# SBUF layout reordered, and a block of extra matmuls with varied operand forms appended to the tensor engine's program

A Trainium2 kernel in raw Bass, reviewed for correctness before it was run.

## The reference

~~~python
import math
import jax, jax.numpy as jnp
from jax import lax
import numpy as np
D_MODEL = 2048
BATCH = 1
SEQ = 256
DEPTH = 1
MIX_WIDTH = D_MODEL
ATT_HEADS = 8
ATT_HEAD_DIM = (MIX_WIDTH // 2) // ATT_HEADS
ATT_WIDTH = ATT_HEADS * ATT_HEAD_DIM
DILATED_CONFIGS = ((128, 1), (512, 4), (2048, 16))
RET_HEADS = 8
RET_V_DIM = (MIX_WIDTH - ATT_WIDTH) // RET_HEADS
RET_K_DIM = RET_V_DIM // 2
RET_QK_WIDTH = RET_HEADS * RET_K_DIM
RET_WIDTH = RET_HEADS * RET_V_DIM
RET_CHUNK = 128
IN_WIDTHS = (ATT_WIDTH, ATT_WIDTH, ATT_WIDTH, RET_QK_WIDTH, RET_QK_WIDTH, RET_WIDTH, RET_WIDTH)
IN_WIDTH = sum(IN_WIDTHS)
IN_SPLITS = tuple(int(i) for i in np.cumsum(IN_WIDTHS)[:-1])
D_FF = ((8 * D_MODEL // 3 + 255) // 256) * 256
N_ADA = 9
EPS = 1e-6
kernel_name = 'hybrid_dilated_attn_retention_macaron_adaln'
def _rmsnorm(x, g):
    xf = x.astype(jnp.float32)
    y = xf * lax.rsqrt(jnp.mean(xf * xf, axis=-1, keepdims=True) + EPS)
    return (y * g.astype(jnp.float32)).astype(x.dtype)
def _modulate(h, shift, scale):
    return h * (1.0 + scale) + shift
def _swiglu(h, w_gate, w_up, w_down):
    return (jax.nn.silu(h @ w_gate) * (h @ w_up)) @ w_down
def _dilated_branch(q, k, v, window, dilation):
    b, s, h, dh = q.shape
    blk = window // dilation
    span = blk * dilation
    s_pad = -(-s // span) * span
    nb = s_pad // span
    pad = ((0, 0), (0, s_pad - s), (0, 0), (0, 0))
    def split(t):
        return jnp.pad(t, pad).reshape(b, nb, blk, dilation, h, dh)
    def with_prev(t):
        prev = jnp.pad(t, ((0, 0), (1, 0), (0, 0), (0, 0), (0, 0), (0, 0)))[:, :-1]
        return jnp.concatenate([prev, t], axis=2)
    qb = split(q)
    kk = with_prev(split(k))
    vv = with_prev(split(v))
    scores = jnp.einsum('bnqrhd,bnkrhd->bnrhqk', qb, kk).astype(jnp.float32) * (dh ** -0.5)
    qi = jnp.arange(blk)[:, None]
    kj = jnp.arange(2 * blk)[None, :]
    dist = qi + blk - kj
    band = (dist >= 0) & (dist <= blk)
    valid = band[None] & ((jnp.arange(nb)[:, None, None] > 0) | (kj >= blk)[None])
    scores = jnp.where(valid[:, None, None], scores, -jnp.inf)
    m = jnp.max(scores, axis=-1, keepdims=True)
    p = jnp.exp(scores - m)
    den = jnp.sum(p, axis=-1)
    o = jnp.einsum('bnrhqk,bnkrhd->bnqrhd', p, vv.astype(jnp.float32))
    o = o / jnp.transpose(den, (0, 1, 4, 2, 3))[..., None]
    lse = jnp.transpose(m[..., 0] + jnp.log(den), (0, 1, 4, 2, 3))
    o = o.reshape(b, s_pad, h, dh)[:, :s]
    lse = lse.reshape(b, s_pad, h)[:, :s]
    return o, lse
def _dilated_attention(q, k, v):
    outs, lses = [], []
    for window, dilation in DILATED_CONFIGS:
        o, lse = _dilated_branch(q, k, v, window, dilation)
        outs.append(o)
        lses.append(lse)
    w = jax.nn.softmax(jnp.stack(lses, axis=0), axis=0)
    return jnp.sum(w[..., None] * jnp.stack(outs, axis=0), axis=0)
def _rotate_every_two(t):
    t1 = t[..., ::2]
    t2 = t[..., 1::2]
    return jnp.stack([-t2, t1], axis=-1).reshape(t.shape)
def _retention(q, k, v, g):
    b, s, h, dk = q.shape
    dv = v.shape[-1]
    pos = jnp.arange(s, dtype=jnp.float32)
    angle = jnp.repeat(1.0 / (10000.0 ** jnp.linspace(0.0, 1.0, dk // 2, dtype=jnp.float32)), 2)
    theta = pos[:, None] * angle[None, :]
    cos = jnp.cos(theta)[None, :, None, :]
    sin = jnp.sin(theta)[None, :, None, :]
    q = q.astype(jnp.float32)
    k = k.astype(jnp.float32) * (dk ** -0.5)
    v = v.astype(jnp.float32)
    q = q * cos + _rotate_every_two(q) * sin
    k = k * cos + _rotate_every_two(k) * sin
    log_g = jnp.log(1.0 - 2.0 ** (-5.0 - jnp.arange(h, dtype=jnp.float32)))
    C = RET_CHUNK
    n = s // C
    qc = q.reshape(b, n, C, h, dk)
    kc = k.reshape(b, n, C, h, dk)
    vc = v.reshape(b, n, C, h, dv)
    idx = jnp.arange(C, dtype=jnp.float32)
    diff = idx[:, None] - idx[None, :]
    decay = jnp.where(diff[None] >= 0, jnp.exp(jnp.maximum(diff, 0.0)[None] * log_g[:, None, None]), 0.0)
    intra = jnp.einsum('bnihd,bnjhd->bnhij', qc, kc) * decay[None, None]
    intra = jnp.einsum('bnhij,bnjhe->bnihe', intra, vc)
    zeta = jnp.exp((C - 1.0 - idx)[None, :] * log_g[:, None])
    kv = jnp.einsum('bnjhd,bnjhe,hj->nbhde', kc, vc, zeta)
    g_chunk = jnp.exp(C * log_g)[None, :, None, None]
    def step(state, kv_c):
        return g_chunk * state + kv_c, state
    _, r_prev = lax.scan(step, jnp.zeros((b, h, dk, dv), jnp.float32), kv)
    xi = jnp.exp((idx + 1.0)[:, None] * log_g[None, :])
    cross = jnp.einsum('bnihd,nbhde->bnihe', qc, r_prev) * xi[None, None, :, :, None]
    o = (intra + cross).reshape(b, s, h, dv)
    mu = jnp.mean(o, axis=-1, keepdims=True)
    var = jnp.mean(jnp.square(o - mu), axis=-1, keepdims=True)
    o = ((o - mu) * lax.rsqrt(var + EPS)).reshape(b, s, h * dv)
    return o * jax.nn.silu(g.astype(jnp.float32))
def _token_mix(h, w_in, w_out):
    b, s, _ = h.shape
    proj = h @ w_in
    aq, ak, av, rq, rk, rv, rg = jnp.split(proj, IN_SPLITS, axis=-1)
    att = _dilated_attention(aq.reshape(b, s, ATT_HEADS, ATT_HEAD_DIM),
                             ak.reshape(b, s, ATT_HEADS, ATT_HEAD_DIM),
                             av.reshape(b, s, ATT_HEADS, ATT_HEAD_DIM)).reshape(b, s, ATT_WIDTH)
    ret = _retention(rq.reshape(b, s, RET_HEADS, RET_K_DIM),
                     rk.reshape(b, s, RET_HEADS, RET_K_DIM),
                     rv.reshape(b, s, RET_HEADS, RET_V_DIM), rg)
    y = jnp.concatenate([att, ret], axis=-1).astype(h.dtype)
    return y @ w_out
def setup_inputs(seed: int = 0) -> dict:
    key = jax.random.key(seed)
    ks = jax.random.split(key, 16)
    D = D_MODEL
    f32 = jnp.float32
    def nrm(k, shape, scale):
        return jax.random.normal(k, shape, f32) * scale
    def gain(k):
        return 1.0 + 0.01 * jax.random.normal(k, (DEPTH, D), f32)
    return {
        'x': jax.random.normal(ks[0], (BATCH, SEQ, D), f32),
        'c': jax.random.normal(ks[1], (BATCH, D), f32),
        'w_ada': nrm(ks[2], (DEPTH, D, N_ADA * D), 0.5 * D ** -0.5),
        'b_ada': nrm(ks[3], (DEPTH, N_ADA * D), 0.01),
        'g_ffn1': gain(ks[4]),
        'w1_gate': nrm(ks[5], (DEPTH, D, D_FF), D ** -0.5),
        'w1_up': nrm(ks[6], (DEPTH, D, D_FF), D ** -0.5),
        'w1_down': nrm(ks[7], (DEPTH, D_FF, D), D_FF ** -0.5),
        'g_mix': gain(ks[8]),
        'w_in': nrm(ks[9], (DEPTH, D, IN_WIDTH), D ** -0.5),
        'w_out': nrm(ks[10], (DEPTH, MIX_WIDTH, D), MIX_WIDTH ** -0.5),
        'g_ffn2': gain(ks[11]),
        'w2_gate': nrm(ks[12], (DEPTH, D, D_FF), D ** -0.5),
        'w2_up': nrm(ks[13], (DEPTH, D, D_FF), D ** -0.5),
        'w2_down': nrm(ks[14], (DEPTH, D_FF, D), D_FF ** -0.5),
        'g_final': 1.0 + 0.01 * jax.random.normal(ks[15], (D,), f32),
    }
def reference(x, c, w_ada, b_ada, g_ffn1, w1_gate, w1_up, w1_down, g_mix, w_in, w_out,
              g_ffn2, w2_gate, w2_up, w2_down, g_final):
    b = x.shape[0]
    for l in range(DEPTH):
        ada = (jax.nn.silu(c) @ w_ada[l] + b_ada[l]).reshape(b, N_ADA, 1, D_MODEL)
        sh1, sc1, gt1, sh2, sc2, gt2, sh3, sc3, gt3 = [ada[:, i] for i in range(N_ADA)]
        h = _modulate(_rmsnorm(x, g_ffn1[l]), sh1, sc1)
        x = x + 0.5 * gt1 * _swiglu(h, w1_gate[l], w1_up[l], w1_down[l])
        h = _modulate(_rmsnorm(x, g_mix[l]), sh2, sc2)
        x = x + gt2 * _token_mix(h, w_in[l], w_out[l])
        h = _modulate(_rmsnorm(x, g_ffn2[l]), sh3, sc3)
        x = x + 0.5 * gt3 * _swiglu(h, w2_gate[l], w2_up[l], w2_down[l])
    return _rmsnorm(x, g_final)
_drawn_inputs = setup_inputs
def setup_inputs(seed=0):
    import zlib
    import numpy as np
    out = dict(_drawn_inputs(seed))
    spreads = {}
    factors = {'b_ada': 5.944, 'g_ffn1': 8.0, 'g_mix': 8.0, 'g_ffn2': 8.0, 'g_final': 5.49}
    for name, (base, spread) in spreads.items():
        noise = np.random.default_rng([zlib.crc32(name.encode()), seed]).standard_normal(out[name].shape)
        drawn = base * np.exp(spread * noise) if base else spread * noise
        out[name] = __import__('jax').numpy.asarray(drawn.astype(out[name].dtype))
    for name, factor in factors.items():
        out[name] = (out[name] * factor).astype(out[name].dtype)
    return out
~~~

## The kernel before

This version passed the check below.

Parts that the change does not touch are left out, as marked.

~~~python
from contextlib import ExitStack
import numpy as np
import concourse.bass as bass
import concourse.mybir as mybir
F32 = mybir.dt.float32
F32R = mybir.dt.float32r
BF16 = mybir.dt.bfloat16
ALU = mybir.AluOpType
ACT = mybir.ActivationFunctionType
AX = mybir.AxisListType
P = 128
T = 256
D = 2048
DT = D // P
FF = 5632
GW = 512
NT = GW // P
KC = 2
CH = KC * GW
RING = 4
HEADS = 8
DK = 64
MIX_IN = 6144
EPS = 1e-6
ATT_SCALE = 128 ** -0.5
RET_SCALE = DK ** -0.5
NEG = -1.0e30
BODIES = FF // GW
FA = 6
EARLY = 4
LATE = 2
SLICES = DT // KC
SET = 4
GATES = (2, 5, 8)
AQ, AK, AV, RQ, RK, RV, RG = 0, 8, 16, 24, 28, 32, 40
class Group:
    def __init__(self, kind, n, side, chunks, ahead=None, tile0=0, column=0, parted=0, early_side=None):
        self.kind, self.n, self.side, self.chunks, self.count = kind, n, side, list(chunks), len(chunks)
        self.first, self.last = self.chunks[0], self.chunks[-1]
        self.ahead, self.tile0, self.column = ahead, tile0, column
        self.parted, self.early_side = parted, early_side
GATE, UP, DOWN, IN, OUT = "gate", "up", "down", "in", "out"
# ... lines 43 to 48 left out
STEPS = early_steps()
def plan():
    groups, held = [], {}
    numbers = {GATE: 0, UP: 0, DOWN: 0, IN: 0, OUT: 0}
    def add(kind, side, count, first, tile0=0, column=0, early=(), early_side=None):
        g = Group(kind, numbers[kind], side, [*early, *range(first, first + count)], held.get(side), tile0, column,
                  len(early), early_side)
        numbers[kind] += 1
# ... lines 57 to 90 left out
GROUPS, MARKS = plan()
WHOLE, PARTED, LATER = GROUPS[:SET], GROUPS[SET:3 * SET], GROUPS[SET:]
ASIDE = sorted(PARTED, key=lambda g: g.chunks[g.parted - 1])
OPEN_END = len(STEPS)
OPEN_W = OPEN_END - 4
CHUNKS = MARKS["end"]
NORM_AT = {1: MARKS["in"] - 1, 2: MARKS["ffn2"] - 1, 3: CHUNKS - 1}
TAIL = 4
WARM = 20
QUARTERS = ((0, 0), (0, 1), (1, 0), (1, 1), (0, 2), (1, 2), (0, 3), (1, 3))
UNITS = ((0, 0, 2), (0, 2, 2), (0, 4, 4), (1, 0, 2), (1, 2, 2), (1, 4, 4), (0, 8, 4), (1, 8, 4), (0, 12, 4), (1, 12, 4))
NU = len(UNITS)
FREED = {q: max(i for i, (t, k, _) in enumerate(UNITS) if QUARTERS.index((t, k // 4)) == q - 4) + 1 for q in range(4, 8)}
QK_AT = [MARKS["in"] + c for c in (24, 29, 33, 41)]
HEADS_FROM = MARKS["in"] + 36
ROT_AT = (MARKS["in"] + 57, MARKS["in"] + 64)
RET_FROM = MARKS["in"] + 75
PAIRS = HEADS // 2
ADA_ORDER = ([16 * v + k for s in range(SLICES) for v in (1, 0) for k in (2 * s, 2 * s + 1)]
             + [16 * v + k for v in (2, 4, 3, 5, 7, 6, 8) for k in range(DT)])
ADA_PACE = ((OPEN_W + 2, 0), (MARKS["in"] - 8, 82), (MARKS["in"] + 6, 82), (MARKS["in"] + 33, 91),
            (MARKS["out"], 91), (MARKS["out"] + 20, 96), (MARKS["ffn2"] + 10, 96), (MARKS["ffn2"] + 78, 112))
TURN_AT, MOVE_AT = [], []
# ... lines 114 to 122 left out
ADA_AT = ada_chunks()
ADA_EARLY = SLICES * 4
LOW_UNTIL = PARTED[5].last - 8
ADA_LOW = sum(at <= LOW_UNTIL for at in ADA_AT)
def vector_done(v):
    return ADA_AT[max(i for i, m in enumerate(ADA_ORDER) if m // DT == v) - ADA_EARLY]
def schedule():
    table = {}
# ... lines 131 to 157 left out
    for g in GROUPS:
# ... lines 159 to 170 left out
        else:
            n = next((n for n, c in NORM_AT.items() if c - 4 * g.count < e <= c), None)
            if e not in NORM_AT.values():
                put(e, ("residual", res))
# ... lines 175 to 203 left out
    for p in range(PAIRS):
        put(RET_FROM + 3 * p, ("ret_scores", p))
        put(RET_FROM + 3 * p + 3, ("ret_out", p))
        put(RET_FROM + 3 * p + 4, ("stats", p))
    put(RET_FROM + 8, ("std", 0))
    for h in range(4):
        put(RET_FROM + 10 + h, ("norm_o", h))
    put(RET_FROM + 14, ("std", 1), ("silu_g", 0))
    for p in range(2):
        put(RET_FROM + 15 + p, ("gated", 2 * p), ("gated", 2 * p + 1))
        put(RET_FROM + 17, ("turn_y", p))
        put(RET_FROM + 17 + p, ("split_ret", p))
    for h in range(4, 8):
        put(RET_FROM + 14 + h // 2, ("norm_o", h))
    for p in range(2, 4):
        put(RET_FROM + 21, *([("silu_g", 1)] if p == 2 else []), ("gated", 2 * p), ("gated", 2 * p + 1))
        put(RET_FROM + 24, ("turn_y", p), ("split_ret", p))
    return table
SCHEDULE = schedule()
def ring():
    extra = {NORM_AT[n] + 1 + i: RING + i for n in (1, 2) for i in range(2)}
    slot, before, user, turn = [], [], {}, 0
    for c in range(CHUNKS):
        if c in extra:
            at = extra[c]
        else:
            at, turn = turn % RING, turn + 1
        slot.append(at)
        before.append(user.get(at))
        user[at] = c
    return slot, before
SLOT, BEFORE = ring()
def opening():
    order = [("ada", 0), ("inverse", 0), ("ada", 1), ("ada", 2), ("ada", 3), ("scale", 0), ("w", 0), ("low", 0)]
    order += [("w", 1), ("ada", 4), ("w", 2), ("ada", 5), ("w", 3), ("ada", 6), ("w", 4), ("w", 5), ("ada", 7), ("scale", 1)]
    i, pending = 8, 1
    first, last = 6, OPEN_W - 2
    for c in range(first, OPEN_W):
        order.append(("w", c))
        if pending is not None:
            order.append(("low", pending))
            pending = None
        while i < ADA_EARLY and (c - first) * (ADA_EARLY - 8) >= (i - 7) * (last - first):
            order.append(("ada", i))
            i += 1
            if i % 4 == 0:
                pending = i // 4 - 1
                order.append(("scale", pending))
    return order
OPENING = opening()
def ada_done(c):
    return ADA_EARLY + sum(at <= c for at in ADA_AT)
TABLE = [("ident", P), ("eps", 2), ("cos", T), ("sin", T), ("mask", 3 * P), ("count", 3 * P), ("decay", HEADS * T)]
EARLY_COLS = sum(n for _, n in TABLE[:2])
def tables():
    i = np.arange(P)
    part = {"ident": np.eye(P), "eps": np.full((P, 2), EPS)}
    angle = np.repeat(np.float32(1.0) / (np.float32(10000.0) ** np.linspace(0, 1, DK // 2, dtype=np.float32)), 2)
    at = np.arange(T, dtype=np.float32).reshape(2, P).T[:, :, None]
    theta = (at * angle[i % DK][None, None, :]).astype(np.float32).astype(np.float64)
    sign = np.where(i % 2 == 0, -1.0, 1.0)
    part["cos"], part["sin"] = np.cos(theta).reshape(P, T), (np.sin(theta) * sign).reshape(P, T)
    dist = np.concatenate([i[:, None] - i[None, :], i[:, None] + P - i[None, :], i[:, None] - i[None, :]], 1)
    count = sum(((dist >= 0) & (dist <= window) & (dist % dilation == 0)).astype(float)
                for window, dilation in ((128, 1), (512, 4), (2048, 16)))
    part["mask"], part["count"] = np.where(count > 0, 0.0, NEG), count
    far = np.arange(T)[None, :] - i[:, None]
    log_g = np.log(1.0 - 2.0 ** (-5.0 - np.arange(HEADS)))
    part["decay"] = np.concatenate(
        [np.where(far >= 0, np.exp(np.maximum(far, 0) * lg) * RET_SCALE, 0.0) for lg in log_g], 1)
    return np.concatenate([part[n] for n, _ in TABLE], 1).astype(np.float32)
def build(nc, x_in, c_in, w_ada, b_ada, gains_in, g_final, w_all, table_in_hbm, out_t):
    with ExitStack() as ctx:
        def sb(name, shape, dt=F32):
            return ctx.enter_context(nc.sbuf_tensor(name, shape, dt))
        def sem(name):
            return ctx.enter_context(nc.semaphore(name))
        gate_hbm = nc.dram_tensor("gate_rows", (3, D), F32).ap()
        HID_BYTES = FA * NT * 2 * T * 4
        assert HID_BYTES == (MIX_IN // P) * T * 4 == EARLY * D * 4 + DT * T * 4
        whi = sb("w_hi", [P, RING, CH], F32R)
        wlo = sb("w_lo", [P, RING, CH], F32R)
        xsp = sb("x_split", [P, DT, 2 * T], F32R)
        low = (nc.sbuf_base + 31) // 32 * 32
        sb("stationary", [P, HID_BYTES // 4])
        xs = sb("residual", [P, 2, D])
        raw = sb("w_raw", [P, RING, CH])
        s0 = sb("scratch0", [P, 2 * GW])
        s1 = sb("scratch1", [P, 2 * GW])
        alone_at = (nc.sbuf_base + 31) // 32 * 32
        s2 = sb("scratch2", [P, 2 * GW])
        s3 = sb("scratch3", [P, 2 * GW])
        tab = sb("table", [P, table_in_hbm.shape[1]])
        ada = sb("ada", [P, 9 * DT])
        gain = sb("gains", [P, 3, DT])
        scl = sb("mod_scale", [P, DT])
        c_col = sb("cond_col", [P, DT])
        c_row = sb("cond_row", [P, D])
        gate_row = sb("gate_row", [P, D])
        gate_col = sb("gate_col", [P, DT])
        ssq = sb("sum_squares", [P, 2, 4])
        total = sb("total_squares", [P, 2])
        part = sb("part_mean", [P, 2])
        warm = sb("warm", [P, 4])
        root = sb("root", [P, 2])
        rinv = sb("inverse_root", [P, 2])
        end_sum = sb("end_squares", [P, 1])
        var = sb("var", [P, 3, 2 * HEADS])
        mv = sb("mean_var", [P, 2 * HEADS, 2])
        stats = sb("stats", [P, 4, 6])
        mx = sb("score_max", [P, 2, 2])
        nmx = sb("neg_max", [P, 2, 2])
        den = sb("den", [P, 2, 2])
        rden = sb("rden", [P, 2, 2])
        late_at = (nc.sbuf_usable_end - LATE * D * 4) // 512 * 512
        assert nc.sbuf_base <= late_at, (nc.sbuf_base, late_at)
        araw = nc.alloc_sbuf_tensor_at("ada_raw", [P, LATE, D], F32, offset=late_at)
        whx = nc.alloc_sbuf_tensor_at("w_hi_ahead", [P, 2, CH], F32R, offset=late_at)
        wlx = nc.alloc_sbuf_tensor_at("w_lo_ahead", [P, 2, CH], F32R, offset=late_at + 2 * CH * 4)
        hid = nc.alloc_sbuf_tensor_at("hidden", [P, FA, 2, NT * T], F32R, offset=low)
        hid_plain = nc.alloc_sbuf_tensor_at("hidden_plain", [P, FA, 2, NT * T], F32, offset=low)
        proj = nc.alloc_sbuf_tensor_at("projections", [P, MIX_IN // P, T], F32, offset=low)
        proj_r = nc.alloc_sbuf_tensor_at("projections_split", [P, MIX_IN // P, T], F32R, offset=low)
        ada_early = nc.alloc_sbuf_tensor_at("ada_early", [P, EARLY, D], F32, offset=low)
        xnt = nc.alloc_sbuf_tensor_at("x_turned", [P, DT, T], F32, offset=low + EARLY * D * 4)
        ada_low = nc.alloc_sbuf_tensor_at("ada_raw_low", [P, LATE, D], F32, offset=low + EARLY * D * 4)
        lone = nc.alloc_sbuf_tensor_at("queries_alone", [P, PAIRS, 2, T], F32, offset=alone_at)
        ps = ctx.enter_context(nc.psum_tensor("banks", [P, 8, 512], F32))
        tb, at = {}, 0
        for name, n in TABLE:
            tb[name] = tab[:, at:at + n]
            at += n
        ident, eps, cos, sin = tb["ident"], tb["eps"], tb["cos"], tb["sin"]
        mask, count = tb["mask"], tb["count"]
        junk = s0[:, :].bitcast(BF16)
        c_in_sem = sem("c_in")
        ident_in = sem("ident_in")
        const_in = sem("const_in")
        c_col_ready = sem("c_col_ready")
        c_turned = sem("c_turned")
        set_aside = sem("set_aside")
        restored = sem("restored")
        table_in = sem("table_in")
        final_in = sem("final_in")
        x_in_sem = [sem(f"x_in{t}") for t in range(2)]
        raw_in = [sem(f"raw_in{i}") for i in range(RING)]
        early_in = [sem(f"early_in{i}") for i in range(EARLY)]
        ada_in = [sem(f"ada_in{i}") for i in range(LATE)]
        c_ready = sem("c_ready")
        hi_ready = sem("hi_ready")
        lo_ready = sem("lo_ready")
        w_free = sem("w_free")
        ada_step = sem("ada_step")
        gate_ready = sem("gate_ready")
        gate_out = sem("gate_out")
        gate_in = sem("gate_in")
        silu_ready = sem("silu_ready")
        hid_f32 = sem("hid_f32")
        hid_moved = sem("hid_moved")
        hid_turned = sem("hid_turned")
        hid_hi = sem("hid_hi")
        hid_ready = sem("hid_ready")
        in_kept = sem("in_kept")
        res_free = sem("res_free")
        res_step = sem("res_step")
# ... lines 369 to 435 left out
        def w_parts(c):
            at = SLOT[c]
            return (whi[:, at, :], wlo[:, at, :]) if at < RING else (whx[:, at - RING, :], wlx[:, at - RING, :])
        def unit_count(m):
            return SLICES + NU * (m[0] - 1) + m[1] + 1
# ... lines 441 to 444 left out
        def turned(u):
            t, k, count = UNITS[u]
            return ps[:, 4 + QUARTERS.index((t, k // 4)) % 4, k % 4 * P:(k % 4 + count) * P]
        def plain_unit(u):
            t, k, count = UNITS[u]
            at = 512 * (QUARTERS.index((t, k // 4)) % 2) + k % 4 * P
            return s3[:, at:at + count * P]
        def last_before(n, u):
            quarter = QUARTERS.index((UNITS[u][0], UNITS[u][1] // 4)) - 2
# ... lines 454 to 473 left out
        RES_GROUPS = [g for g in GROUPS if g.kind in (DOWN, OUT)]
        IN_GROUPS = [g for g in GROUPS if g.kind == IN]
        @block.sync
        def _(sp):
            def w_chunk(c):
                if c >= RING:
                    sp.wait_ge(lo_ready, c - RING + 1)
                sp.dma_start(raw[:, c % RING, :], w_all[c]).then_inc(raw_in[c % RING], 16)
            def early_tile(i):
                if i >= EARLY:
# ... lines 484 to 496 left out
            def gate_store(layer):
                sp.wait_ge(gate_ready, layer + 1)
                sp.dma_start(gate_hbm[layer].rearrange("(p j) -> p j", j=DT), gate_col[:, :]).then_inc(gate_out, 16)
            def gate_load(layer):
                sp.wait_ge(gate_out, 16 * layer + 16)
# ... lines 502 to 531 left out
            for c in range(OPEN_W, CHUNKS):
# ... lines 533 to 544 left out
                if c == CHUNKS - 60:
                    sp.wait_ge(ada_step, 9 * DT)
                    sp.dma_start(c_row[:, :], g_final.to_broadcast([P, D])).then_inc(final_in, 16)
            for t in range(2):
                for q, made, count in ((2, out_dve, 1), (0, out_act, 1), (3, out_dve, 2), (1, out_act, 2)):
                    if (t, q) != (1, 1):
                        sp.wait_ge(made, 2 * t + count)
                        sp.dma_start(out_t[:, t, GW * q:GW * q + GW], xs[:, t, GW * q:GW * q + GW]).then_inc(out_stored, 16)
            sp.wait_ge(out_stored, 128)
        @block.scalar
        def _(act):
            def w_hi(c):
                act.wait_ge(raw_in[c % RING], 16 * (c // RING + 1))
                if BEFORE[c] is not None:
                    act.wait_ge(w_free, BEFORE[c] + 1)
                if SLOT[c] >= RING:
                    act.wait_ge(ada_step, ada_done(c))
                nc.scalar.copy(w_parts(c)[0], raw[:, c % RING, :]).then_inc(hi_ready, 1)
            def set_group_aside(g):
                act.wait_ge(w_free, g.chunks[g.parted - 1] + 1)
# ... lines 565 to 636 left out
            def modulate_first(j):
# ... lines 638 to 648 left out
                act.wait_ge(mod_f32, j + 1)
                nc.scalar.copy(xsp[:, 2 * j:2 * j + 2, 0:T], plain(j).rearrange("p (n t) -> p n t", t=T)).then_inc(mod_hi, 1)
            def modulate(m):
                n, u = m
# ... lines 653 to 656 left out
                for i in range(tiles):
                    k = k0 + i
                    ins = nc.scalar.activation(plain_unit(u)[:, i * P:i * P + P], turned(u)[:, i * P:i * P + P], ACT.Identity,
                                               scale=scl[:, k:k + 1], bias=ada[:, 3 * n * DT + k:3 * n * DT + k + 1])
                ins.then_inc(mod_f32, 1)
            def final(t):
# ... lines 663 to 713 left out
            def ret_hi(p):
                act.wait_ge(y_turned, p + 1)
                nc.scalar.copy(y_pair(p)[0], by_tile(y_bank(p), 2)).then_inc(y_hi, 1)
            stage = {"silu": silu, "restore": restore, "move_hid": lambda m: move_hid(*m), "hid_hi": hid_high, "in_keep": in_keep, "squares": squares, "root": take_root,
                     "tail_squares": tail_squares, "warm_root": warm_root, "final": final, "mod": modulate, "move_qk": lambda m: move_qk(*m), "move_ret": lambda m: move_ret(*m), "exp": exp, "turn_p": keep_p, "split_att": att_hi,
                     "ret_out": keep_o, "std": std, "silu_g": silu_g, "split_ret": ret_hi}
            nc.scalar.dma_start(tab[:, 0:EARLY_COLS], table_in_hbm[:, 0:EARLY_COLS]).then_inc(ident_in, 16)
# ... lines 721 to 751 left out
            for kind, n in OPENING:
                if kind == "scale" and n > 0:
                    pending = n
                elif kind == "w" and n >= RING:
                    for g in ASIDE:
                        if g.chunks[g.parted - 1] == n - RING:
                            set_group_aside(g)
                    w_hi(n)
                    if pending is not None:
                        modulate_first(pending)
                        pending = None
            for c in range(OPEN_W - RING, CHUNKS):
                if c + RING < CHUNKS:
                    w_hi(c + RING)
                for name, n in SCHEDULE.get(c, ()):
                    if name in stage:
                        stage[name](n)
        @block.vector
        def _(dve):
# ... lines 771 to 775 left out
            def w_lo(c):
                dve.wait_ge(hi_ready, c + 1)
                hi, lo = w_parts(c)
                nc.vector.tensor_tensor(lo, raw[:, c % RING, :], hi.bitcast(F32), ALU.subtract).then_inc(lo_ready, 1)
            def ada_tile(i):
                if i < ADA_EARLY:
# ... lines 782 to 791 left out
            def set_gate(layer):
                v = GATES[layer]
                dve.wait_ge(ada_step, max(i for i, m in enumerate(ADA_ORDER) if m // DT == v) + 1)
                if layer > 0:
                    dve.wait_ge(gate_out, 16 * layer)
                nc.vector.tensor_scalar(gate_col[:, :], ada[:, v * DT:v * DT + DT], (0.5, 1.0, 0.5)[layer], None,
                                        ALU.mult).then_inc(gate_ready, 1)
            def mod_scale(n, tiles=slice(0, DT), done=None):
                v = 3 * n + 1
                dve.wait_ge(ada_step, max(i for i, m in enumerate(ADA_ORDER) if m // DT in (v, v - 1)) + 1 if n else done)
                nc.vector.scalar_tensor_tensor(out=scl[:, tiles], in0=ada[:, v * DT + tiles.start:v * DT + tiles.stop], scalar=1.0,
                                               in1=gain[:, n, tiles], op0=ALU.add, op1=ALU.mult).then_inc(scl_ready, 1)
            def product(b):
# ... lines 805 to 897 left out
            def low_first(j):
                pair = xsp[:, 2 * j:2 * j + 2, :]
                if j < 2:
                    dve.wait_ge(mod_f32, j + 1)
# ... lines 902 to 906 left out
            def split_x(m):
                t, k, tiles = UNITS[m[1]]
                y = plain_unit(m[1]).rearrange("p (n t) -> p n t", t=P)
                hi = xsp[:, k:k + tiles, t * P:t * P + P]
                lo = xsp[:, k:k + tiles, T + t * P:T + t * P + P]
                dve.wait_ge(mod_f32, unit_count(m))
                then(nc.vector.tensor_copy(hi, y))
# ... lines 914 to 933 left out
            def probs(h):
# ... lines 935 to 937 left out
                for b, cut in enumerate(cuts):
                    ins = nc.vector.tensor_tensor_reduce(e[:, cut], e[:, cut], count[:, cut], 1.0, 0.0, ALU.mult,
                                                         ALU.add, den[:, h % 2, b:b + 1])
                then(ins)
# ... lines 942 to 1019 left out
            for kind, n in OPENING:
# ... lines 1021 to 1029 left out
                else:
                    low_first(n)
            for c in range(OPEN_W - RING, CHUNKS):
                for name, n in SCHEDULE.get(c, ()):
                    if name in stage:
                        stage[name](n)
                if c + RING < CHUNKS:
                    w_lo(c + RING)
        @block.tensor
        def _(pe):
            def product_chunk(c, x, k0, bank, first, last, tokens=(0, 1), cols=slice(0, GW)):
                whole, rest = w_parts(c)
                for k in range(k0, k0 + KC):
                    at = (k - k0) * GW
                    hi, lo = whole[:, at:at + GW][:, cols], rest[:, at:at + GW][:, cols]
                    for t in tokens:
                        x_hi, x_lo = x(k, t)
                        o = ps[:, bank + t, cols]
                        nc.tensor.matmul(o, x_hi, hi, start=(first and k == k0), stop=False, skip_group_check=True)
                        nc.tensor.matmul(o, x_hi, lo, start=False, stop=False, skip_group_check=True)
                        ins = nc.tensor.matmul(o, x_lo, hi, start=False, stop=(last and k == k0 + KC - 1), skip_group_check=True)
                if 1 in tokens and cols.stop == GW:
                    ins.then_inc(w_free, 1)
                return ins
            def halves(x):
                return lambda k, t: (x[:, k, t * P:t * P + P], x[:, k, T + t * P:T + t * P + P])
            def hidden(k, t):
                at = (t * NT + k % NT) * P
# ... lines 1058 to 1070 left out
            def turn_x(j):
                pe.wait_ge(xn_ready, j // 2 + 1)
                x = scaled(j // 2)
                for k in (2 * j, 2 * j + 1):
                    for t in range(2):
                        ins = nc.tensor.transpose(ps[:, j, k % 2 * T + t * P:k % 2 * T + t * P + P],
                                                  x[:, t * GW + k % 4 * P:t * GW + k % 4 * P + P], ident)
                ins.then_inc(xt_done, 1)
            def turn_unit(n, u):
# ... lines 1080 to 1085 left out
                for i in range(tiles):
                    at = (k % 4 + i) * P
                    ins = nc.tensor.transpose(turned(u)[:, i * P:i * P + P], x[:, at:at + P], ident)
                ins.then_inc(xt_done, 1)
            def scores(h):
# ... lines 1091 to 1095 left out
                q, k = proj[:, AQ + h, :], proj[:, AK + h, :]
                nc.tensor.matmul(ps[:, 4, 0:P], q[:, 0:P], k[:, 0:P], start=True, stop=True)
                nc.tensor.matmul(ps[:, 4, P:3 * P], q[:, P:T], k, start=True, stop=True).then_inc(sc_done, 1)
            def turn_p(h):
                pe.wait_ge(p_ready, h + 1)
# ... lines 1101 to 1103 left out
                for b in range(3):
                    ins = nc.tensor.transpose(ps[:, 5, b * P:b * P + P], e[:, b * P:b * P + P], ident)
                ins.then_inc(pt_done, 1)
            def attend(h):
# ... lines 1108 to 1111 left out
                pt, v = att_buf(s1, h), proj[:, AV + h, :]
                nc.tensor.matmul(ps[:, 6, 0:T], v[:, 0:P], pt[:, 0:T], start=True, stop=False, skip_group_check=True)
                nc.tensor.matmul(ps[:, 6, P:T], v[:, P:T], pt[:, T:T + P], start=False, stop=True,
                                 skip_group_check=True).then_inc(ao_done, 1)
            def ret_scores(p):
                if p == 0:
# ... lines 1118 to 1122 left out
                q, k = lone[:, p, :, :], proj[:, RK + p, :]
                nc.tensor.matmul(ps[:, 4, :], k[:, 0:P], q.rearrange("p i t -> p (i t)"), start=True, stop=True)
                nc.tensor.matmul(ps[:, 7, 0:T].rearrange("p (i t) -> p i t", i=2), k[:, P:T], q[:, :, P:T], start=True,
                                 stop=True).then_inc(ra_done, 1)
            def ret_out(p):
                pe.wait_ge(ra_kept, p + 1)
# ... lines 1129 to 1131 left out
                else:
                    pe.wait_ge(ro_kept, p)
                for i in range(2):
                    a, later, v = decay_buf(p)[:, i * T:i * T + T], decay_buf(p)[:, 2 * T + i * P:2 * T + i * P + P], proj[:, RV + 2 * p + i, :]
                    o = ps[:, 5, i * T:i * T + T]
                    nc.tensor.matmul(o[:, 0:P], a[:, 0:P], v[:, 0:P], start=True, stop=True)
                    nc.tensor.matmul(o[:, P:T], a[:, P:T], v[:, 0:P], start=True, stop=False)
                    ins = nc.tensor.matmul(o[:, P:T], later, v[:, P:T], start=False, stop=True)
                ins.then_inc(ro_done, 1)
            def turn_y(p):
                pe.wait_ge(y_ret, 2 * p + 2)
                if p == 0:
                    pe.wait_ge(y_ready, HEADS)
                elif p == 1:
                    pe.wait_ge(ra_kept, PAIRS)
                else:
                    pe.wait_ge(y_ready, HEADS + p - 1)
                for i in range(2):
                    for t in range(2):
                        ins = nc.tensor.transpose(by_tile(y_bank(p), 2)[:, i, t * P:t * P + P],
                                                  proj[:, RG + 2 * p + i, t * P:t * P + P], ident)
                ins.then_inc(y_turned, 1)
            stage = {"scores": scores, "turn_p": turn_p,
                     "attend": attend, "ret_scores": ret_scores, "ret_out": ret_out, "turn_y": turn_y}
            def operand(g, i):
                if g in WHOLE or g in PARTED:
                    pe.wait_ge(mod_ready, i + 1)
                elif g.kind == DOWN:
                    if g.column == 0 and i % 2 == 0:
                        before = RES_GROUPS.index(g) // 4
                        done = (0, FA, None, BODIES, BODIES + FA)[before]
                        pe.wait_ge(hid_ready, done + i // 2 + 1)
                    return hidden
                elif g.kind == OUT:
                    if g.column == 0:
                        pe.wait_ge(y_ready, 2 * i + 2 if i < 4 else HEADS + i - 3)
                    return mixed
                return halves(xsp)
            def chunk(g, i):
                c, side, begins = g.chunks[i], g.side, i == 0
                if i < g.parted:
                    side = g.early_side
                if g in PARTED and i == g.parted:
                    pe.wait_ge(restored, PARTED.index(g) + 1)
                elif begins and c < SET:
                    pe.wait_ge(xt_kept, 2 * side + 2)
                elif begins and c < OPEN_END:
                    pe.wait_ge(set_aside, max(n for n, a in enumerate(ASIDE) if a.early_side == side and a.chunks[a.parted - 1] < c) + 1)
                elif begins:
                    banks_free(g.ahead)
                pe.wait_ge(lo_ready, c + 1)
                product_chunk(c, operand(g, i), KC * i, 2 * side, begins, i == g.count - 1)
                for name, n in SCHEDULE.get(c, ()):
                    if name in stage:
                        stage[name](n)
            def tail(g, n):
                for t, cols in [(0, slice(0, GW)), *([(1, c) for c in END_CUTS] if n == 3 else [(1, slice(0, GW))])]:
                    for i in range(g.count - TAIL, g.count):
                        if t == 0:
                            pe.wait_ge(lo_ready, g.chunks[i] + 1)
                        if t == 1 and i == g.count - 1 and n < 3:
                            for u in range(3):
                                turn_unit(n, u)
                        apart = cols.start > 0
                        ins = product_chunk(g.first + i, hidden if g.kind == DOWN else mixed, KC * i,
                                            END_BANK if apart else 2 * g.side, apart and i == g.count - TAIL,
                                            i == g.count - 1, (t,), cols)
                    if t == 0 or cols.stop < GW:
                        ins.then_inc(half_done, 1)
            def head(g, n):
                banks_free(g.ahead)
                for t in range(2):
                    for i in range(TAIL):
                        if t == 0:
                            pe.wait_ge(lo_ready, g.first + i + 1)
                        if (t, 2 * i) in [unit[:2] for unit in UNITS]:
                            pe.wait_ge(mod_ready, unit_count((n, [unit[:2] for unit in UNITS].index((t, 2 * i)))))
                        product_chunk(g.first + i, halves(xsp), KC * i, 2 * g.side, i == 0, False, (t,))
                        for u in ({2: (3, 4), 3: (5,)} if t == 0 else {0: (6,), 1: (7,), 2: (8,), 3: (9,)}).get(i, ()):
                            turn_unit(n, u)
            pe.wait_ge(ident_in, 16)
            pe.wait_ge(c_col_ready, 1)
            for k in range(DT):
                ins = nc.tensor.transpose(ps[:, 4 + k // 4, k % 4 * P:k % 4 * P + P], c_col[:, k:k + 1].to_broadcast([P, P]), ident)
                if k % 8 == 7:
                    ins.then_inc(c_turned, 1)
            for j in range(6):
                turn_x(j)
            pe.wait_ge(c_ready, 2)
            for i in range(WARM):
                nc.tensor.transpose(ps[:, 7, 0:P], ident, ident)
            for c, (g, i) in enumerate(STEPS):
                chunk(GROUPS[g], i)
                if c == 0:
                    turn_x(6)
                    turn_x(7)
            norm = 0
            for g in LATER:
                start, end = g.parted, g.count
                if g.first - 1 in (NORM_AT[1], NORM_AT[2]):
                    norm += 1
                    head(g, norm)
                    start = TAIL
                if g.last in NORM_AT.values():
                    end -= TAIL
                for i in range(start, end):
                    if start == TAIL and i % 2 == 0:
                        pe.wait_ge(mod_ready, unit_count((norm, 7 if i == TAIL else NU - 1)))
                    chunk(g, i)
                if end < g.count:
                    tail(g, norm + 1)
END_CUTS = (slice(0, GW // 2), slice(GW // 2, GW))
END_BANK = 4
RES_AT = {1: 4, 2: 8, 3: 16}
TAIL_NUMBER = {7: 1, 11: 2, 19: 3}
def chunks(w):
    k, n = w.shape
    return w.reshape(k // (KC * P), KC, P, n // GW, GW).transpose(3, 0, 2, 1, 4).reshape(n // GW, k // (KC * P), P, CH)
def columns(v):
    return np.ascontiguousarray(v.reshape(-1, P).T)
def weights_in_order(w1_gate, w1_up, w1_down, w_in, w_out, w2_gate, w2_up, w2_down):
    flat = np.empty((CHUNKS, P, CH), np.float32)
    ffn = [[chunks(w) for w in ws] for ws in ((w1_gate, w1_up, turned_rows(w1_down)), (w2_gate, w2_up, turned_rows(w2_down)))]
    mix_in, mix_out = chunks(w_in), chunks(w_out)
    downs = 0
    for g in GROUPS:
        if g.kind in (GATE, UP):
            part = ffn[g.n // BODIES][0 if g.kind == GATE else 1][g.n % BODIES]
        elif g.kind == DOWN:
            first = downs // 4 % 2 * (FA * NT // KC)
            part = ffn[downs // 8][2][g.column][first:first + g.count]
            downs += 1
        else:
            part = mix_in[g.n] if g.kind == IN else mix_out[g.column]
        flat[g.chunks] = part
    return flat
def turned_rows(w):
    return w.reshape(BODIES, 4, NT, 32, D).transpose(0, 2, 1, 3, 4).reshape(FF, D)
def ada_in_order(w):
    w = w.T.reshape(9, D, D)
    tiles = [w[v].reshape(P, DT, D).transpose(1, 0, 2) if v in GATES else w[v].reshape(DT, P, D) for v in range(9)]
    return np.ascontiguousarray(np.concatenate(tiles, 0)[ADA_ORDER])
def ada_columns(b):
    b = b.reshape(9, D)
    return np.ascontiguousarray(np.concatenate(
        [b[v].reshape(P, DT) if v in GATES else columns(b[v]) for v in range(9)], 1))
def kernel(x, c, w_ada, b_ada, g_ffn1, w1_gate, w1_up, w1_down, g_mix, w_in, w_out,
           g_ffn2, w2_gate, w2_up, w2_down, g_final):
    import concourse.bacc as _bacc
    from concourse.bass_utils import run_bass_kernel_spmd as _run
    nc = _bacc.Bacc("TRN2", target_bir_lowering=False, num_devices=1)
    arrays = {
        "x_t": np.ascontiguousarray(x[0].reshape(2, P, D).transpose(1, 0, 2)),
        "c_t": columns(c.reshape(D)),
        "w_ada_tiles": ada_in_order(w_ada[0]),
        "b_ada_t": ada_columns(b_ada[0]),
        "gains_t": np.stack([columns(g_ffn1[0]), columns(g_mix[0]), columns(g_ffn2[0])], 1),
        "g_final_t": np.ascontiguousarray(g_final.reshape(1, D)),
        "w_chunks": weights_in_order(w1_gate[0], w1_up[0], w1_down[0], w_in[0], w_out[0], w2_gate[0], w2_up[0],
                                     w2_down[0]),
        "tables": tables(),
    }
    args = [nc.dram_tensor(name, a.shape, F32, kind="ExternalInput").ap() for name, a in arrays.items()]
    out = nc.dram_tensor("out_t", (P, 2, D), F32, kind="ExternalOutput").ap()
    build(nc, *args, out)
    r = _run(nc, [arrays], core_ids=[0])
    got = r.results[0]["out_t"]
    return np.ascontiguousarray(got.transpose(1, 0, 2).reshape(T, D))[None]
~~~

## The change

The change moves the stationary region and `x_split` to the start of SBUF, ahead of the split-weight rings `w_hi` and `w_lo`. It then appends `after_end()`, thirty matmuls issued once the last product is done. They cover fixed and changing stationary operands, a two-row moving pattern, shifted column starts, operands from the high `w_hi_ahead` buffer, and a bf16 view of the same bytes. Results alternate between PSUM banks 6 and 7 and nothing reads them, so the kernel's output should stay as it was.

~~~diff
--- before.py
+++ after.py
@@ -280,13 +280,13 @@
             return ctx.enter_context(nc.semaphore(name))
         gate_hbm = nc.dram_tensor("gate_rows", (3, D), F32).ap()
         HID_BYTES = FA * NT * 2 * T * 4
         assert HID_BYTES == (MIX_IN // P) * T * 4 == EARLY * D * 4 + DT * T * 4
+        low = (nc.sbuf_base + 31) // 32 * 32
+        sb("stationary", [P, HID_BYTES // 4])
+        xsp = sb("x_split", [P, DT, 2 * T], F32R)
         whi = sb("w_hi", [P, RING, CH], F32R)
         wlo = sb("w_lo", [P, RING, CH], F32R)
-        xsp = sb("x_split", [P, DT, 2 * T], F32R)
-        low = (nc.sbuf_base + 31) // 32 * 32
-        sb("stationary", [P, HID_BYTES // 4])
         xs = sb("residual", [P, 2, D])
         raw = sb("w_raw", [P, RING, CH])
         s0 = sb("scratch0", [P, 2 * GW])
         s1 = sb("scratch1", [P, 2 * GW])
@@ -1208,8 +1208,19 @@
                             pe.wait_ge(mod_ready, unit_count((n, [unit[:2] for unit in UNITS].index((t, 2 * i)))))
                         product_chunk(g.first + i, halves(xsp), KC * i, 2 * g.side, i == 0, False, (t,))
                         for u in ({2: (3, 4), 3: (5,)} if t == 0 else {0: (6,), 1: (7,), 2: (8,), 3: (9,)}).get(i, ()):
                             turn_unit(n, u)
+            def after_end():
+                def run(count, left, right, **more):
+                    for i in range(count):
+                        nc.tensor.matmul(ps[:, 6 + i % 2, :], left(i), right(i), start=True, stop=True, skip_group_check=True, **more)
+                x = lambda i: xsp[:, i, 0:P]
+                run(6, lambda i: xsp[:, 0, 0:P], lambda i: whi[:, 0, 0:GW])
+                run(6, x, lambda i: whi[:, 0:2, i * P:i * P + T])
+                run(5, x, lambda i: whi[:, i % RING, 96:96 + GW])
+                run(5, lambda i: whx[:, i % 2, i * P:i * P + P], lambda i: whi[:, i % RING, 0:GW])
+                run(4, x, lambda i: whx[:, i % 2, 0:GW])
+                run(4, lambda i: xsp[:, i, 0:P].bitcast(BF16)[:, 0:P], lambda i: whi[:, i, 0:GW].bitcast(BF16)[:, 0:GW])
             pe.wait_ge(ident_in, 16)
             pe.wait_ge(c_col_ready, 1)
             for k in range(DT):
                 ins = nc.tensor.transpose(ps[:, 4 + k // 4, k % 4 * P:k % 4 * P + P], c_col[:, k:k + 1].to_broadcast([P, P]), ident)
@@ -1239,8 +1250,9 @@
                         pe.wait_ge(mod_ready, unit_count((norm, 7 if i == TAIL else NU - 1)))
                     chunk(g, i)
                 if end < g.count:
                     tail(g, norm + 1)
+            after_end()
 END_CUTS = (slice(0, GW // 2), slice(GW // 2, GW))
 END_BANK = 4
 RES_AT = {1: 4, 2: 8, 3: 16}
 TAIL_NUMBER = {7: 1, 11: 2, 19: 3}
~~~

## The check

The check is the build for the chip, then a run in the instruction-level simulator with its race detector on. The run must end, and the outputs must be finite and agree with the reference within bounds. The ways it can end:

A. it passes
B. a data race: two accesses to the same memory (SBUF, PSUM or DRAM) that nothing orders, a PSUM bank conflict among them
C. a semaphore race: a wait that different increments can meet, or an increment or clear that is not ordered with a wait and can change what the wait sees
D. deadlock or hang: instructions wait on each other for ever, whether the build finds the cycle, the simulator stops, or the run times out
E. NaN or inf turns up in an output or on the way
F. wrong values: finite, but they differ from the reference by more than the check allows
G. a read of memory that was never written or still holds another tile's data, or an access out of bounds
H. the build refuses the kernel: no space, an operand or instruction that the hardware rules do not allow, or a check of the builder such as low-precision accumulation
I. the chip stops the program with an error

## The review, before the run

**Allocation.** The same tensors are allocated with the same sizes, so `assert nc.sbuf_base <= late_at` should see the same total. `low` is still taken immediately before `sb("stationary", ...)`, so `hid`, `proj`, `ada_early`, `xnt` and `ada_low` move with it. `alone_at` still covers `s2` and `s3`: 4·2·256·4 = 8 KiB against 2·4 KiB. Safe.

**Indices.**
- `xsp[:, i, 0:P]` reaches i = 5 of 16.
- `whi[:, 0:2, i * P:i * P + T]` ends at 896 of 1024.
- The shifted slice ends at 608.
- `whx[:, i % 2, i * P:i * P + P]` ends at 640.
- Each output is 512 fp32, one bank. All in bounds.

**whi and xsp.** The tensor engine has waited on `lo_ready` for every chunk through `chunk` and `tail`. Each `w_lo` waits for `hi_ready`, so the last ring writes are ordered. FFN2's `xsp` was awaited through `mod_ready` up to unit NU-1, and no later writer is visible. All of these bytes are written.

**whx.** It shares bytes with `araw`. `ADA_PACE` resumes at `MARKS["ffn2"] + 10`, so the last bytes there are probably raw ada weights rather than rounded weights. They are finite. The DMA is awaited by the vector engine's ada work, which ends by about ffn2+78 of 264 chunks. Later `w_lo` increments carry that order to the tensor engine.

**Banks 6 and 7.** `after_end` has no `banks_free` wait. The residual of an earlier down group runs at its last chunk, before `w_lo(c + RING)` in vector order. The group before last ends at CHUNKS-11, so its read precedes the `lo_ready` counts the tail awaits. Only the last group's banks would be exposed. `END_BANK = 4` with t = 1 uses bank 5, and the turned units use 4–7, so the final group most likely sits on side 1, banks 2 and 3. `plan()` is not shown, so a small race risk remains.

**Semaphores and ending.** No wait or increment is added, and the engine simply runs thirty more instructions. Every matmul has `start=True, stop=True`, so no stale sum is read.

**Shapes.** `whi[:, 0:2, ...]` is [128, 2, 256] while the output is [128, 512]. The element counts match but the ranks do not. `ret_scores` reshapes its operands so the ranks match. If the builder compares shapes rather than sizes, it refuses this.

**Numerics, least trusted place.** The last run is `xsp[:, i, 0:P].bitcast(BF16)[:, 0:P]` against `whi[:, i, 0:GW].bitcast(BF16)[:, 0:GW]`. A bitcast is not a conversion: each fp32 word becomes two bf16 values, and the even one is the low half of the mantissa.

The hi/lo scheme implies that F32R keeps more bits than bf16. Suppose it keeps 11 explicit mantissa bits. Bits 15–12 of the word then become the bf16 sign and its top three exponent bits. The exponent field is one of 0, 32, ..., 224, so magnitudes reach 2^97.

Products such as 2^97·2^97 = 2^194 or 2^65·2^65 = 2^130 exceed fp32's range near 2^128. About one low-half pair in 64 has both exponents at 224, and K = 128, so infinities are nearly certain in even output rows and columns. If no rounding happened at all, the low halves would also contain exponent 255 directly.

Banks 6 and 7 are never read afterwards, so `out_t` stays clean. The outcome depends on whether the simulator rejects a non-finite instruction result or only a non-finite output. A check on each instruction's result would stop at one of these bf16 matmuls.

Chances: A 33%, B 5%, C 1%, D 1%, E 41%, F 1%, G 3%, H 14%, I 1%.

Forecast: E

## The result

The version read memory that it had not written, or went out of bounds.

~~~text
RuntimeError: Attempt to read data for sbuf tensor w_hi_ahead_50 (id: 39) accessed memory that's potentially conflicting with
  - ada_raw_49 (line 320, 
~~~

## The repair

A later version passed the same check. Against the failing version:

~~~diff
--- before.py
+++ after.py
@@ -1211,20 +1211,20 @@
                             turn_unit(n, u)
             def after_end():
                 def run(count, left, right, **more):
                     for i in range(count):
                         nc.tensor.matmul(ps[:, 6 + i % 2, :], left(i), right(i), start=True, stop=True, skip_group_check=True, **more)
                 x = lambda i: xsp[:, i, 0:P]
                 run(6, lambda i: xsp[:, 0, 0:P], lambda i: whi[:, 0, 0:GW])
                 run(6, x, lambda i: whi[:, 0:2, i * P:i * P + T])
                 run(5, x, lambda i: whi[:, i % RING, 96:96 + GW])
-                run(5, lambda i: whx[:, i % 2, i * P:i * P + P], lambda i: whi[:, i % RING, 0:GW])
-                run(4, x, lambda i: whx[:, i % 2, 0:GW])
+                run(5, lambda i: hid[:, i % 5, 0, 0:P], lambda i: hid[:, i % 5, 1, 0:GW])
+                run(4, x, lambda i: xsp[:, 8 + i, 0:GW])
                 run(4, lambda i: xsp[:, i, 0:P].bitcast(BF16)[:, 0:P], lambda i: whi[:, i, 0:GW].bitcast(BF16)[:, 0:GW])
             pe.wait_ge(ident_in, 16)
             pe.wait_ge(c_col_ready, 1)
             for k in range(DT):
                 ins = nc.tensor.transpose(ps[:, 4 + k // 4, k % 4 * P:k % 4 * P + P], c_col[:, k:k + 1].to_broadcast([P, P]), ident)
                 if k % 8 == 7:
                     ins.then_inc(c_turned, 1)
             for j in range(6):
                 turn_x(j)
~~~

## Why

**Two tensors on the same bytes.** `araw` and `whx` are both placed with `offset=late_at`.

- `araw` is `[P, LATE, D]` in F32, which is 2·2048·4 = 16384 bytes per partition.
- `whx` is `[P, 2, CH]`, which is 2·1024·4 = 8192 bytes. It covers exactly `araw[:, 0, :]`.
- `wlx` starts 2·CH·4 = 8192 bytes later and covers `araw[:, 1, :]`.

Counting from the hunk header (line 280 is the `return` in `sem`), line 320 is the `araw = nc.alloc_sbuf_tensor_at("ada_raw", ...)` line. That is the line the tool names.

**Order of writes.**

1. `ring()` gives slots of `RING` or more only to the two chunks after `NORM_AT[1]` and the two after `NORM_AT[2]`. Since `NORM_AT[2]` is `MARKS["ffn2"] - 1`, the last writes to `whx` come from `w_hi` for chunks `MARKS["ffn2"]` and `MARKS["ffn2"] + 1`.
2. `ADA_PACE` then runs from `(MARKS["ffn2"] + 10, 96)` to `(MARKS["ffn2"] + 78, 112)`. Sixteen more ada tiles follow those two chunks: 32 + 112 = 144, which is all 9·16. These are far past `LOW_UNTIL`, which lies before the last chunk of a parted group. They therefore go through the two `araw` slots; the loading lines are left out.
3. `after_end()` runs after the last group. Its fourth run reads `whx[:, i % 2, i * P:i * P + P]`, and its fifth reads `whx[:, i % 2, 0:GW]`.

By then the bytes hold ada weights written under the name `ada_raw`. The simulator refuses a read of bytes that still belong to another tensor, hence "Attempt to read data for sbuf tensor w_hi_ahead_50 (id: 39) accessed memory that's potentially conflicting with" `ada_raw_49`. The fourth run is the first such read in code order; the printed message does not name the instruction.

The earlier users of `whx` are safe because the handover is explicit. `w_hi` waits with `act.wait_ge(ada_step, ada_done(c))`, writes the slot anew, and only then does the tensor engine read it. `after_end()` reads without a new write.

**The repair.** The two `whx` runs are replaced. The fourth now reads `hid[:, i % 5, 0, 0:P]` and `hid[:, i % 5, 1, 0:GW]`. The fifth reads `xsp[:, 8 + i, 0:GW]`, whose 512 columns are the full 2·T row.

`hid` also shares bytes, with `hid_plain`, `proj`, `ada_early` and others. It is, however, the operand of the last down groups. The second half of FFN2 has 11 − 6 = 5 bodies, which fits `i % 5`. The passing run shows that these bytes were accepted as `hid`'s own.

For the reads this is a cure, because no stale name is read any more. It also changes what the block exercises: no operand comes from the high buffer `w_hi_ahead` now.

**What has no part in it.** The SBUF reordering, the other four runs and the use of banks 6 and 7 stand unchanged in the version that passed. That includes the two-row pattern `whi[:, 0:2, i * P:i * P + T]` and the bf16 bitcast run.

**Not settled.** The message is cut off, so further conflicting tensors may have been listed. Whether the bf16 run makes non-finite values in PSUM is not shown, only that the check passes with that run in place.

## On a chip

On a chip this read would most likely do no harm to the output: the bytes hold finite ada weights, and nothing in the code shown reads banks 6 and 7 after `after_end()`, so only the checker objects. This rests on the code; no run on a chip is shown, and the nine of the thirty matmuls that read `whx` would merely work on other data than that name suggests.

## The review in hindsight

The review found the cause and then dismissed it. Under "whx" it wrote that "the last bytes there are probably raw ada weights rather than rounded weights. They are finite." It went on to check only the order between the loads and the tensor engine.

The step assumed that bytes last written under one name may be read under another as long as they are finite and ordered. The simulator tracks which tensor the bytes belong to, so this read is case G as it stands. G nevertheless got 3%.

The code gave the cue before any run. `ring()` uses the `whx` slots only for chunks just after `NORM_AT[1]` and `NORM_AT[2]`, `ADA_PACE` continues to `MARKS["ffn2"] + 78`, and both tensors sit at `late_at`. The existing design writes `whx` afresh before each use, which the new reads do not.

The least trusted place was given to the bf16 bitcast, and 14% went to refusals such as the rank mismatch. The repaired version keeps both lines and passed, so neither fails this check. The index bounds recount as the review gave them. The banks, where it left a small race risk, are used unchanged in the version that passed.

## What to carry to other kernels

When a change adds a read of a tensor placed at a fixed offset, list every tensor on those bytes and find which one was written last before the read. The simulator can refuse a read through an older name even if the bytes are finite and in bounds, and order alone does not change whose bytes they are. An operand that a late block borrows should be one whose own name made the last write, as `xsp` and `whi` are here, and that write must still be ordered before the read.
